# mLSTM branch of the projection phase: PSUM layout and PE/DVE hand-off for the in-block scores and the carried-state products

A Trainium2 kernel in raw Bass, reviewed for correctness before it was run.

## The reference

~~~python
import math
import jax
import jax.numpy as jnp
from jax import lax
D_MODEL = 1024
BATCH = 1
SEQ = 1024
DEPTH = 1
CHUNK = 64
Q_BLOCK = 128
HEAD_DIM = D_MODEL // 16
NEG_INF = -1e30
H_A = 4
H_IDX = 4
D_IDX = HEAD_DIM // 2
TOPK_MAX = 256
H_B = 4
CONV_K = 4
H_C = 4
N_PREV_CHUNKS = 8
MAX_REL_PAST = 128
N_REL = CHUNK + MAX_REL_PAST
H_D = 4
DQ_D = HEAD_DIM // 2
W_A = H_A * HEAD_DIM
W_B = H_B * HEAD_DIM
W_C = H_C * HEAD_DIM
W_D = H_D * 2 * DQ_D
W_BRANCH = W_A
N_BRANCH = 4
COL_SIZES = (W_A, W_A, W_A, H_IDX * D_IDX, D_IDX, H_IDX,
             W_B, W_B, W_B, H_B, H_B, W_B,
             W_C, W_C, W_C,
             W_D, W_D, W_D)
C_IN = sum(COL_SIZES)
N_GROUPS = 4
EXPERTS_PER_GROUP = 8
N_EXPERTS = N_GROUPS * EXPERTS_PER_GROUP
TOP_K_INNER = 2
F_EXPERT = D_MODEL // 2
MOE_BLOCK = 128
kernel_name = 'hybrid_gated_dsa_mlstm_band_diffattn_hmoe'
def rmsnorm(x, g, eps=1e-6):
    xf = x.astype(jnp.float32)
    y = xf * lax.rsqrt(jnp.mean(xf * xf, axis=-1, keepdims=True) + eps)
    return (y * g.astype(jnp.float32)).astype(x.dtype)
def head_rmsnorm(x, g):
    h, d = x.shape[-2:]
    return rmsnorm(x, g.reshape(h, d))
def chunk_visible(t_pos, s_pos):
    return (s_pos // CHUNK) <= (t_pos // CHUNK)
def causal_dwconv(x, w, b):
    k, c = w.shape
    y = lax.conv_general_dilated(x, w[:, None, :].astype(x.dtype), window_strides=(1,),
                                 padding=[(k - 1, 0)], dimension_numbers=('NWC', 'WIO', 'NWC'),
                                 feature_group_count=c)
    return y + b.astype(x.dtype)
def split_columns(proj):
    parts = []
    off = 0
    for sz in COL_SIZES:
        parts.append(proj[..., off:off + sz])
        off += sz
    return parts
def dsa_mixer(q, k, v, q_idx, k_idx, w_idx):
    b, s, h, dh = q.shape
    topk = min(TOPK_MAX, s // 4)
    nqb = s // Q_BLOCK
    s_pos = jnp.arange(s)
    k_idx32 = k_idx.astype(jnp.float32)
    def to_blocks(a):
        return jnp.moveaxis(a.reshape(b, nqb, Q_BLOCK, *a.shape[2:]), 1, 0)
    def gather_rows(a, idx):
        return jax.vmap(lambda ab, ib: ab[ib])(a, idx)
    def block(args):
        qb, qib, wib, blk = args
        t_pos = blk * Q_BLOCK + jnp.arange(Q_BLOCK)
        visible = chunk_visible(t_pos[:, None], s_pos[None, :])
        rel = jnp.maximum(jnp.einsum('bqhd,bsd->bqhs', qib.astype(jnp.float32), k_idx32), 0.0)
        score = jnp.einsum('bqhs,bqh->bqs', rel, wib.astype(jnp.float32))
        score = jnp.where(visible[None], score, NEG_INF)
        _, sel = lax.top_k(score, topk)
        sel_ok = chunk_visible(t_pos[None, :, None], sel)
        k_sel = gather_rows(k, sel)
        v_sel = gather_rows(v, sel)
        logits = jnp.einsum('bqhd,bqkhd->bhqk', qb, k_sel).astype(jnp.float32) * (dh ** -0.5)
        logits = jnp.where(sel_ok[:, None], logits, NEG_INF)
        p = jax.nn.softmax(logits, axis=-1).astype(v.dtype)
        return jnp.einsum('bhqk,bqkhd->bqhd', p, v_sel)
    out = lax.map(block, (to_blocks(q), to_blocks(q_idx), to_blocks(w_idx), jnp.arange(nqb)))
    return jnp.moveaxis(out, 0, 1).reshape(b, s, h, dh)
def mlstm_mixer(q, k, v, i_pre, f_pre, o_pre, norm_g):
    b, s, h, d = q.shape
    n_chunks = s // CHUNK
    def to_chunks(a):
        a = a.reshape(b, n_chunks, CHUNK, h, *a.shape[3:])
        return jnp.moveaxis(jnp.moveaxis(a, 1, 0), 3, 2)
    qc = to_chunks(q.astype(jnp.float32))
    kc = to_chunks(k.astype(jnp.float32) * (d ** -0.5))
    vc = to_chunks(v.astype(jnp.float32))
    ic = to_chunks(i_pre.astype(jnp.float32))
    lfc = to_chunks(jax.nn.log_sigmoid(f_pre.astype(jnp.float32)))
    causal = jnp.tril(jnp.ones((CHUNK, CHUNK), dtype=bool))
    def step(carry, xs):
        c_mat, n_vec, m = carry
        qt, kt, vt, it, lft = xs
        cum = jnp.cumsum(lft, axis=-1)
        dmat = cum[..., :, None] - cum[..., None, :] + it[..., None, :]
        dmat = jnp.where(causal, dmat, NEG_INF)
        m_inter = cum + m[..., None]
        m_t = jnp.maximum(m_inter, jnp.max(dmat, axis=-1))
        w = jnp.exp(dmat - m_t[..., None]) * jnp.einsum('bhtd,bhsd->bhts', qt, kt)
        inter = jnp.exp(m_inter - m_t)
        num = inter[..., None] * jnp.einsum('bhtk,bhvk->bhtv', qt, c_mat) + jnp.einsum('bhts,bhsv->bhtv', w, vt)
        den = inter * jnp.einsum('bhtk,bhk->bht', qt, n_vec) + jnp.sum(w, axis=-1)
        h_t = num / jnp.maximum(jnp.abs(den), jnp.exp(-m_t))[..., None]
        cum_end = cum[..., -1]
        g = cum_end[..., None] - cum + it
        m_new = jnp.maximum(cum_end + m, jnp.max(g, axis=-1))
        carry_scale = jnp.exp(cum_end + m - m_new)
        src = jnp.exp(g - m_new[..., None])
        c_new = carry_scale[..., None, None] * c_mat + jnp.einsum('bhs,bhsv,bhsk->bhvk', src, vt, kt)
        n_new = carry_scale[..., None] * n_vec + jnp.einsum('bhs,bhsk->bhk', src, kt)
        return (c_new, n_new, m_new), h_t
    init = (jnp.zeros((b, h, d, d), jnp.float32), jnp.zeros((b, h, d), jnp.float32),
            jnp.zeros((b, h), jnp.float32))
    _, hc = lax.scan(step, init, (qc, kc, vc, ic, lfc))
    hs = jnp.moveaxis(jnp.moveaxis(hc, 2, 3), 0, 1).reshape(b, s, h, d).astype(q.dtype)
    return jax.nn.sigmoid(o_pre) * head_rmsnorm(hs, norm_g)
def chunk_band_attention(q, k, v, rel_bias):
    b, s, h, d = q.shape
    n_chunks = s // CHUNK
    n_band = N_PREV_CHUNKS + 1
    qc = q.reshape(b, n_chunks, CHUNK, h, d)
    pad = ((0, 0), (N_PREV_CHUNKS, 0), (0, 0), (0, 0), (0, 0))
    kp = jnp.pad(k.reshape(b, n_chunks, CHUNK, h, d), pad)
    vp = jnp.pad(v.reshape(b, n_chunks, CHUNK, h, d), pad)
    band_idx = jnp.arange(n_chunks)[:, None] + jnp.arange(n_band)[None, :]
    kb = kp[:, band_idx].reshape(b, n_chunks, n_band * CHUNK, h, d)
    vb = vp[:, band_idx].reshape(b, n_chunks, n_band * CHUNK, h, d)
    band_ok = (jnp.arange(n_chunks)[:, None] - N_PREV_CHUNKS + jnp.arange(n_band)[None, :]) >= 0
    key_ok = jnp.repeat(band_ok, CHUNK, axis=1)
    dist = N_PREV_CHUNKS * CHUNK + jnp.arange(CHUNK)[:, None] - jnp.arange(n_band * CHUNK)[None, :]
    rel_id = jnp.clip(dist, -(CHUNK - 1), MAX_REL_PAST) + (CHUNK - 1)
    bias = rel_bias[:, rel_id].astype(jnp.float32)
    logits = jnp.einsum('bcihd,bcphd->bhcip', qc, kb).astype(jnp.float32) * (d ** -0.5) + bias[:, None]
    logits = jnp.where(key_ok[None, None, :, None, :], logits, NEG_INF)
    p = jax.nn.softmax(logits, axis=-1).astype(v.dtype)
    return jnp.einsum('bhcip,bcphd->bcihd', p, vb).reshape(b, s, h, d)
def diff_attention(q, k, v, lam_params, norm_g, lam_init):
    b, s, h, _, dq = q.shape
    lp = lam_params.astype(jnp.float32)
    lam = jnp.exp(jnp.sum(lp[0] * lp[1])) - jnp.exp(jnp.sum(lp[2] * lp[3])) + lam_init
    nqb = s // Q_BLOCK
    s_pos = jnp.arange(s)
    q_blocks = jnp.moveaxis(q.reshape(b, nqb, Q_BLOCK, h, 2, dq), 1, 0)
    def block(args):
        qb, blk = args
        t_pos = blk * Q_BLOCK + jnp.arange(Q_BLOCK)
        visible = chunk_visible(t_pos[:, None], s_pos[None, :])
        logits = jnp.einsum('bqhrd,bshrd->bhrqs', qb, k).astype(jnp.float32) * (dq ** -0.5)
        p = jax.nn.softmax(jnp.where(visible, logits, NEG_INF), axis=-1)
        a = (p[:, :, 0] - lam * p[:, :, 1]).astype(v.dtype)
        return jnp.einsum('bhqs,bshd->bqhd', a, v)
    out = lax.map(block, (q_blocks, jnp.arange(nqb)))
    out = jnp.moveaxis(out, 0, 1).reshape(b, s, h, v.shape[-1])
    return head_rmsnorm(out, norm_g) * (1.0 - lam_init)
def hier_moe(h, gw, gb, ew, eb, w1, w3, w2):
    b, s, d = h.shape
    t = b * s
    xt = h.reshape(t, d)
    g_logits = jnp.einsum('td,dg->tg', xt, gw).astype(jnp.float32) + gb.astype(jnp.float32)
    g_sel = jnp.argmax(g_logits, axis=-1)
    g_gate = jnp.take_along_axis(jax.nn.softmax(g_logits, axis=-1), g_sel[:, None], axis=1)
    e_logits = (jnp.einsum('td,de->te', xt, ew).astype(jnp.float32) + eb.astype(jnp.float32))
    e_logits = e_logits.reshape(t, N_GROUPS, EXPERTS_PER_GROUP)
    e_in_group = jnp.take_along_axis(e_logits, g_sel[:, None, None], axis=1)[:, 0]
    top_v, top_i = lax.top_k(e_in_group, TOP_K_INNER)
    gate = jax.nn.softmax(top_v, axis=-1) * g_gate
    n_assign = t * TOP_K_INNER
    eid = (g_sel[:, None] * EXPERTS_PER_GROUP + top_i).reshape(n_assign).astype(jnp.int32)
    tok = jnp.repeat(jnp.arange(t, dtype=jnp.int32), TOP_K_INNER)
    wt = gate.reshape(n_assign)
    order = jnp.argsort(eid)
    se = eid[order]
    counts = jnp.bincount(eid, length=N_EXPERTS)
    padded = (counts + MOE_BLOCK - 1) // MOE_BLOCK * MOE_BLOCK
    ends_pad = jnp.cumsum(padded)
    starts_pad = ends_pad - padded
    starts = jnp.cumsum(counts) - counts
    dest = starts_pad[se] + (jnp.arange(n_assign) - starts[se])
    n_rows = -(-(n_assign + N_EXPERTS * (MOE_BLOCK - 1)) // MOE_BLOCK) * MOE_BLOCK
    n_blocks = n_rows // MOE_BLOCK
    row_tok = jnp.zeros((n_rows,), jnp.int32).at[dest].set(tok[order])
    row_w = jnp.zeros((n_rows,), jnp.float32).at[dest].set(wt[order])
    block_e = jnp.minimum(jnp.searchsorted(ends_pad, jnp.arange(n_blocks) * MOE_BLOCK, side='right'),
                          N_EXPERTS - 1)
    xs = xt[row_tok].reshape(n_blocks, MOE_BLOCK, d)
    def expert_block(args):
        xb, e = args
        return (jax.nn.silu(xb @ w1[e]) * (xb @ w3[e])) @ w2[e]
    ys = lax.map(expert_block, (xs, block_e)).reshape(n_rows, d)
    out = jnp.zeros((t, d), h.dtype).at[row_tok].add((ys * row_w[:, None]).astype(h.dtype))
    return out.reshape(b, s, d)
def hybrid_layer(x, layer_idx, norm_mix_g, w_in, conv_w, conv_b, i_bias, f_bias, mnorm_g,
                 rel_bias, lam_p, dnorm_g, w_branch, w_gate, w_out, norm_ffn_g,
                 rgw, rgb, rew, reb, w1, w3, w2):
    b, s, d = x.shape
    h = rmsnorm(x, norm_mix_g)
    proj = jnp.einsum('bsd,dc->bsc', h, w_in)
    (qa, ka, va, qi, ki, wi, qb, kb, vb, ib, fb, ob, qc, kc, vc, qd, kd, vd) = split_columns(proj)
    y_a = dsa_mixer(qa.reshape(b, s, H_A, HEAD_DIM), ka.reshape(b, s, H_A, HEAD_DIM),
                    va.reshape(b, s, H_A, HEAD_DIM), qi.reshape(b, s, H_IDX, D_IDX), ki, wi)
    qk_b = jax.nn.silu(causal_dwconv(jnp.concatenate([qb, kb], axis=-1), conv_w, conv_b))
    y_b = mlstm_mixer(qk_b[..., :W_B].reshape(b, s, H_B, HEAD_DIM),
                      qk_b[..., W_B:].reshape(b, s, H_B, HEAD_DIM),
                      vb.reshape(b, s, H_B, HEAD_DIM), ib + i_bias, fb + f_bias,
                      ob.reshape(b, s, H_B, HEAD_DIM), mnorm_g)
    y_c = chunk_band_attention(qc.reshape(b, s, H_C, HEAD_DIM), kc.reshape(b, s, H_C, HEAD_DIM),
                               vc.reshape(b, s, H_C, HEAD_DIM), rel_bias)
    lam_init = 0.8 - 0.6 * math.exp(-0.3 * layer_idx)
    y_d = diff_attention(qd.reshape(b, s, H_D, 2, DQ_D), kd.reshape(b, s, H_D, 2, DQ_D),
                         vd.reshape(b, s, H_D, 2 * DQ_D), lam_p, dnorm_g, lam_init)
    branches = jnp.stack([y_a.reshape(b, s, W_BRANCH), y_b.reshape(b, s, W_BRANCH),
                          y_c.reshape(b, s, W_BRANCH), y_d.reshape(b, s, W_BRANCH)], axis=2)
    up = jnp.einsum('bsnw,nwd->bsnd', branches, w_branch)
    gates = jax.nn.sigmoid(jnp.einsum('bsd,de->bse', h, w_gate)).reshape(b, s, N_BRANCH, d)
    mixed = jnp.sum(gates * up, axis=2)
    x = x + jnp.einsum('bsd,de->bse', mixed, w_out)
    h2 = rmsnorm(x, norm_ffn_g)
    return x + hier_moe(h2, rgw, rgb, rew, reb, w1, w3, w2)
def setup_inputs(seed: int = 0) -> dict:
    key = jax.random.key(seed)
    ks = jax.random.split(key, 24)
    f32 = jnp.float32
    nl = DEPTH
    def nrm(k, shape, scale):
        return jax.random.normal(k, shape, f32) * scale
    return {
        'x': nrm(ks[0], (BATCH, SEQ, D_MODEL), 1.0),
        'norm_mix_g': 1.0 + nrm(ks[1], (nl, D_MODEL), 0.01),
        'w_in': nrm(ks[2], (nl, D_MODEL, C_IN), D_MODEL ** -0.5),
        'conv_w': nrm(ks[3], (nl, CONV_K, 2 * W_B), CONV_K ** -0.5),
        'conv_b': nrm(ks[4], (nl, 2 * W_B), 0.01),
        'mlstm_i_bias': nrm(ks[5], (nl, H_B), 0.1),
        'mlstm_f_bias': jnp.linspace(3.0, 6.0, H_B, dtype=f32)[None, :] + nrm(ks[6], (nl, H_B), 0.1),
        'mlstm_norm_g': 1.0 + nrm(ks[7], (nl, W_B), 0.01),
        'relpos_bias': nrm(ks[8], (nl, H_C, N_REL), 0.1),
        'diff_lambda': nrm(ks[9], (nl, 4, DQ_D), 0.1),
        'diff_norm_g': 1.0 + nrm(ks[10], (nl, W_D), 0.01),
        'w_branch': nrm(ks[11], (nl, N_BRANCH, W_BRANCH, D_MODEL), W_BRANCH ** -0.5),
        'w_gate': nrm(ks[12], (nl, D_MODEL, N_BRANCH * D_MODEL), D_MODEL ** -0.5),
        'w_out': nrm(ks[13], (nl, D_MODEL, D_MODEL), (N_BRANCH * D_MODEL) ** -0.5),
        'norm_ffn_g': 1.0 + nrm(ks[14], (nl, D_MODEL), 0.01),
        'router_group_w': nrm(ks[15], (nl, D_MODEL, N_GROUPS), D_MODEL ** -0.5),
        'router_group_b': nrm(ks[16], (nl, N_GROUPS), 0.01),
        'router_expert_w': nrm(ks[17], (nl, D_MODEL, N_EXPERTS), D_MODEL ** -0.5),
        'router_expert_b': nrm(ks[18], (nl, N_EXPERTS), 0.01),
        'expert_w1': nrm(ks[19], (nl, N_EXPERTS, D_MODEL, F_EXPERT), D_MODEL ** -0.5),
        'expert_w3': nrm(ks[20], (nl, N_EXPERTS, D_MODEL, F_EXPERT), D_MODEL ** -0.5),
        'expert_w2': nrm(ks[21], (nl, N_EXPERTS, F_EXPERT, D_MODEL), F_EXPERT ** -0.5),
        'final_norm_g': 1.0 + nrm(ks[22], (D_MODEL,), 0.01),
    }
def reference(x, norm_mix_g, w_in, conv_w, conv_b, mlstm_i_bias, mlstm_f_bias, mlstm_norm_g,
              relpos_bias, diff_lambda, diff_norm_g, w_branch, w_gate, w_out, norm_ffn_g,
              router_group_w, router_group_b, router_expert_w, router_expert_b,
              expert_w1, expert_w3, expert_w2, final_norm_g):
    for l in range(DEPTH):
        x = hybrid_layer(x, l, norm_mix_g[l], w_in[l], conv_w[l], conv_b[l], mlstm_i_bias[l],
                         mlstm_f_bias[l], mlstm_norm_g[l], relpos_bias[l], diff_lambda[l],
                         diff_norm_g[l], w_branch[l], w_gate[l], w_out[l], norm_ffn_g[l],
                         router_group_w[l], router_group_b[l], router_expert_w[l],
                         router_expert_b[l], expert_w1[l], expert_w3[l], expert_w2[l])
    return rmsnorm(x, final_norm_g)
_drawn_inputs = setup_inputs
def setup_inputs(seed=0):
    import zlib
    import numpy as np
    out = dict(_drawn_inputs(seed))
    spreads = {}
    factors = {'norm_mix_g': 2.824,
     'conv_b': 27.349,
     'mlstm_i_bias': 64.0,
     'mlstm_norm_g': 45.869,
     'relpos_bias': 8.0,
     'diff_lambda': 4.0,
     'diff_norm_g': 27.688,
     'router_group_b': 31.801,
     'router_expert_b': 11.526,
     'final_norm_g': 31.862,
     'norm_ffn_g': 5.579}
    for name, (base, spread) in spreads.items():
        noise = np.random.default_rng([zlib.crc32(name.encode()), seed]).standard_normal(out[name].shape)
        drawn = base * np.exp(spread * noise) if base else spread * noise
        out[name] = jnp.asarray(drawn.astype(out[name].dtype))
    for name, factor in factors.items():
        out[name] = (out[name] * factor).astype(out[name].dtype)
    return out
~~~

## The kernel before

This version passed the check below.

Parts that the change does not touch are left out, as marked.

~~~python
from contextlib import ExitStack
import concourse.bass as bass
from concourse import mybir
F32 = mybir.dt.float32
F32R = mybir.dt.float32r
I32 = mybir.dt.int32
U32 = mybir.dt.uint32
ALU = mybir.AluOpType
ACT = mybir.ActivationFunctionType
AX = mybir.AxisListType
P = 128
SEQ = 1024
DM = 1024
NT = SEQ // P
KC = DM // P
CH = 64
HD = 64
NH = 4
W = NH * HD
DI = 32
TOPK = 256
EPS = 1e-6
NEG = -1e30
TAKEN = -3e38
N_REL = 192
BAND = 640
GW = W + 3 * NH
NG, EG, NE = 4, 8, 32
FE = 512
FT = FE // P
CAP = 96
N_OV = (2 * SEQ - NE) // CAP
SLOTS = (NE + N_OV) * CAP
KB = 1024
T_QI, T_KI, T_QB, T_KB, T_QC, T_KC, T_QA, T_KA, T_QD, T_KD = 0, 1, 2, 4, 6, 8, 10, 12, 14, 16
NTT = 18
NGT = 4 * KC
def width(b):
    return (b + 1) * P
SEL_AT = {}
# ... lines 41 to 44 left out
SEL_COLS = _at
# ... lines 46 to 57 left out
def build(nc, a):
    ctx = ExitStack()
    with ctx:
        first = 16512
        ctx.enter_context(nc.sbuf_tensor("sbuf_room", [P, 207 * 256], F32))
# ... lines 63 to 65 left out
        def sem(name):
            return nc.alloc_semaphore(name=name)
# ... lines 68 to 70 left out
        def dram(name, shape, dt=F32):
            return nc.dram_tensor(name, shape, dt, kind="Internal").ap()
# ... lines 73 to 75 left out
        s.psum = ctx.enter_context(nc.psum_tensor("psum", [P, 8, 512], F32))
        s.ident = sb("ident", [P, P], 204)
        s.h_hi, s.h_lo = sb("h_hi", [P, KC, SEQ], 0, F32R), sb("h_lo", [P, KC, SEQ], 32, F32R)
        s.q1, s.k1, s.v1 = sb("q1", [P, 2, SEQ], 64), sb("k1", [P, 2, SEQ], 72), sb("v1", [P, NT, W], 80)
        s.vB = sb("vB", [P, NT, NH, HD + 1], 80)
        s.q2, s.k2, s.v2 = sb("q2", [P, 2, SEQ], 88.25), sb("k2", [P, 2, SEQ], 96.25), sb("v2", [P, NT, W], 104.25)
# ... lines 82 to 143 left out
        for handle in fresh:
            nc.release_semaphore(handle)
        numbers = [handle.num for handle in fresh]
        def fresh_sem(name):
            return nc.alloc_semaphore(name=name, num=numbers.pop(0))
# ... lines 149 to 209 left out
def project(nc, a, s):
# ... lines 211 to 231 left out
    kt = sb("kt", [P, NT, W], 147.25)
    wts = [sb(f"wts{i}", [P, NH, P], 147.25 + 2 * i) for i in range(2)]
    o_sum = sb("o_sum", [P, NH, HD + 1], 151.25)
    vw = sb("vw", [P, NT - 1, NH, HD + 1], 155.25)
    state = sb("state", [P, NT - 1, NH, HD + 1], 163.25)
    ex = [sb(f"ex{i}", [P, NH, P], 187.25 + 2 * i) for i in range(2)]
    ends = sb("ends", [P, 2, NT, NH], 201.25)
    decay = sb("decay", [P, 3, NT, NH], 201.5)
    inv = sb("inv_b", [P, NH], 205)
    sq = sb("sq_b", [P, NT * NH, HD], 155.25)
# ... lines 242 to 269 left out
    prep_ready, prep_taken = sem("prep_ready"), sem("prep_taken")
    step_ready, state_ready, b_arg = sem("step_ready"), sem("state_ready"), sem("b_arg")
    b_scores, b_exp, b_masked = sem("b_scores"), sem("b_exp"), sem("b_masked")
    b_weights, b_pv, b_normed = sem("b_weights"), sem("b_pv"), sem("b_normed")
    idx_blocks = list(range(2, NT))
    SPILLED = range(T_QC, T_QD)
    kept = {T_QB: s.q1, T_KB: s.k1, T_QD: s.q2, T_KD: s.k2}
    B_AT = T_QC + 2
    def heads_of(x):
        return x.rearrange("p (h d) -> p h d", d=HD + 1)
    def tile_home(i):
# ... lines 281 to 285 left out
    with nc.Block() as block:
# ... lines 287 to 337 left out
        def _(pool):
# ... lines 339 to 361 left out
            for b in range(NT):
                pool.wait_ge(b_exp, b + 1)
                e = ex[b % 2][:, :, :]
                pool.affine_select(out=e, in_=e, compare_op=ALU.is_ge, fill=0.0, base=0,
                                   pattern=[[0, NH], [1, P]], channel_multiplier=-1).then_inc(b_masked, 1)
        @block.scalar
        def _(act):
# ... lines 369 to 486 left out
            act.wait_ge(b_arg, 1)
            nc.scalar.activation(decay[:, :, :, :], decay[:, :, :, :], ACT.Exp).then_inc(prep_taken, 1)
            for i in range(T_QC, NTT):
                b = i - B_AT
                if 0 <= b < NT:
                    act.wait_ge(b_arg, b + 2)
                    nc.scalar.activation(ex[b % 2][:, :, :], ex[b % 2][:, :, :], ACT.Exp).then_inc(b_exp, 1)
                if b == NT:
                    act.wait_ge(squares_summed, 1)
# ... lines 496 to 501 left out
        def _(dve):
# ... lines 503 to 590 left out
                    silu(n - 1)
                s.split_low(dve, T_QB + n + 2)
                convolve(n)
                s.select(link, 4)
            silu(3)
            dve.wait_ge(loads_in, 48)
            for k in range(2):
                ins = nc.vector.tensor_tensor_reduce(out=s.lam_in[:, 2 * k, :], in0=s.lam_in[:, 2 * k, :],
                                                     in1=s.lam_in[:, 2 * k + 1, :], scale=1.0, scalar=0.0,
                                                     op0=ALU.mult, op1=ALU.add, accum_out=s.lam[:, k:k + 1])
            ins.then_inc(lam_ready, 1)
            s.select(link, 34)
            dve.wait_ge(prep_ready, 1)
            link(nc.vector.tensor_copy(ends[:, :, :, :].rearrange("p k t h -> p (k t h)"),
                                       psum[:, 3, 0:2 * NT * NH]))
            link(nc.vector.memset(decay[:, 1:3, 0, :], 0.0))
            nc.vector.tensor_tensor(decay[:, 0, :, :], s.a_tok[:, :, :], ends[:, 0, :, :], ALU.add)
            nc.vector.tensor_tensor(decay[:, 1, 1:NT, :], ends[:, 1, 1:NT, :], ends[:, 0, 0:NT - 1, :],
                                    ALU.subtract)
            nc.vector.tensor_tensor(decay[:, 2, 1:NT, :], ends[:, 0, 1:NT, :], ends[:, 0, 0:NT - 1, :],
                                    ALU.subtract).then_inc(b_arg, 1)
            s.select(link, 8)
            def b_exponent(b):
                if b == 0:
                    dve.wait_ge(neg_in, 16)
                if b >= 2:
                    dve.wait_ge(b_weights, b - 1)
                link(nc.vector.tensor_tensor(ex[b % 2][:, :, :], negb[:, b, :, :],
                                             s.a_tok[:, b, :].unsqueeze(2).to_broadcast([P, NH, P]), ALU.add))
                nc.vector.tensor_scalar(ex[b % 2][:, :, :], ex[b % 2][:, :, :], 0.0, None,
                                        ALU.min).then_inc(b_arg, 1)
            def b_norm(b):
                dve.wait_ge(b_pv, b + 1)
                o = o_sum[:, :, :]
                own = heads_of(psum[:, 3, 0:NH * (HD + 1)])
                if b:
                    link(nc.vector.scalar_tensor_tensor(
                        out=o, in0=heads_of(psum[:, 2, 0:NH * (HD + 1)]), scalar=HD ** -0.5,
                        in1=decay[:, 1, b, :].unsqueeze(2).to_broadcast([P, NH, HD + 1]),
                        op0=ALU.mult, op1=ALU.mult))
                    link(nc.vector.tensor_tensor(o, o, own, ALU.add))
                else:
                    o = own
                link(nc.vector.tensor_tensor(inv[:, :], o[:, :, HD], s.enm[:, b, :], ALU.max))
                link(nc.vector.scalar_tensor_tensor(out=inv[:, :], in0=o[:, :, HD], scalar=-1.0,
                                                    in1=inv[:, :], op0=ALU.mult, op1=ALU.max))
                link(nc.vector.reciprocal(inv[:, :], inv[:, :]))
                nc.vector.tensor_tensor(
                    s.q1[:, :, b * P:(b + 1) * P].rearrange("p c (h d) -> p c h d", d=HD),
                    o[:, :, 0:HD].rearrange("p (c h) d -> p c h d", c=2),
                    inv[:, :].rearrange("p (c h) -> p c h", c=2).unsqueeze(3).to_broadcast([P, 2, 2, HD]),
                    ALU.mult).then_inc(b_normed, 1)
                dve.wait_ge(b_normed, b + 1)
            dve.wait_ge(prep_taken, NT // 2 + 1)
            nc.vector.tensor_tensor(vw[:, :, :, :], s.vB[:, 0:NT - 1, :, :],
                                    decay[:, 0, 0:NT - 1, :].unsqueeze(3).to_broadcast([P, NT - 1, NH, HD + 1]),
                                    ALU.mult).then_inc(state_ready, 1)
            s.split_low(dve, T_QC + 2)
            for b in range(NT - 1):
                dve.wait_ge(step_ready, b + 1)
                step = heads_of(psum[:, b % 4, 0:NH * (HD + 1)])
                if b:
                    link(nc.vector.tensor_tensor(state[:, b, :, :], state[:, b - 1, :, :],
                                                 decay[:, 2, b, :].unsqueeze(2).to_broadcast([P, NH, HD + 1]),
                                                 ALU.mult))
                    ins = nc.vector.tensor_tensor(state[:, b, :, :], state[:, b, :, :], step, ALU.add)
                else:
                    ins = nc.vector.tensor_copy(state[:, b, :, :], step)
                ins.then_inc(state_ready, 1)
                dve.wait_ge(state_ready, b + 2)
            for k in range(2):
                dve.wait_ge(v_stored[k], 32 * NT // 2)
            for i in range(B_AT, NTT):
                b = i - B_AT
                if 0 < b <= NT:
                    b_norm(b - 1)
                if b < NT:
                    b_exponent(b)
                heads = s.q1[:, :, :].rearrange("p c (n d) -> p (c n) d", d=HD)
                if b == NT:
                    link(nc.vector.tensor_tensor(sq[:, :, :], heads, heads, ALU.mult))
                    nc.vector.tensor_reduce(out=ms[:, :], in_=sq[:, :, :], axis=AX.X, op=ALU.add
                                            ).then_inc(squares_summed, 1)
                s.split_low(dve, i + 1)
                if b < NT:
                    s.select(link, 5)
                elif b == NT:
                    dve.wait_ge(roots, 1)
                    link(nc.vector.reciprocal(ms[:, :], ms[:, :]))
                    link(nc.vector.tensor_tensor(heads, heads, ms[:, :].unsqueeze(2).to_broadcast([P, NT * NH, HD]),
                                                 ALU.mult))
                else:
                    dve.wait_ge(gain_ready, 1)
                    yy = s.q1[:, :, :].rearrange("p c (t n) -> p c t n", n=P)
                    nc.vector.tensor_tensor(yy, yy, s.oB[:, :, :].rearrange("p t (c n) -> p c t n", c=2),
                                            ALU.mult).then_inc(s.y_ready, 1)
                    dve.wait_ge(lam_ready, 2)
                    link(nc.vector.tensor_tensor(s.lam[:, 4:5], s.lam[:, 3:4], s.lam[:, 2:3], ALU.subtract))
                    link(nc.vector.tensor_scalar(s.lam[:, 4:5], s.lam[:, 4:5], -0.2, None, ALU.add))
                if b < NT:
                    dve.wait_ge(b_scores, 2 * b + 2)
                    dve.wait_ge(b_masked, b + 1)
                    if b >= 2:
                        dve.wait_ge(b_pv, b - 1)
                    nc.vector.scalar_tensor_tensor(out=wts[b % 2][:, :, :].rearrange("p h n -> p (h n)"),
                                                   in0=psum[:, 1, :], scalar=HD ** -0.5,
                                                   in1=ex[b % 2][:, :, :].rearrange("p h n -> p (h n)"),
                                                   op0=ALU.mult, op1=ALU.mult).then_inc(b_weights, 1)
                s.select(link, 6 if b < NT else 2)
        @block.tensor
        def _(pe):
            pe.wait_ge(ident_ready, 2)
            def tok_part(n, bank, cols, w_hi, w_lo, first, count):
                t = n % NT
                for i in range(first, first + count):
                    k, r = i // 3, i % 3
                    x, w = ((s.h_hi, w_hi), (s.h_hi, w_lo), (s.h_lo, w_hi))[r]
                    ins = nc.tensor.matmul(psum[:, bank, 0:cols], x[:, k, t * P:(t + 1) * P], w[:, k, 0:cols],
                                           start=(i == 0), stop=(i == 3 * KC - 1))
                if first + count == 3 * KC:
                    ins.then_inc(tok_ready, 1)
            def turn(t):
                pe.wait_ge(normed, t + 1)
                for q in range(2):
                    n = 2 * t + q
                    if n >= 4:
                        pe.wait_ge(h_low, n - 3)
                    for c in range(4):
                        ins = nc.tensor.transpose(psum[:, n % 4, c * P:(c + 1) * P],
                                                  xs[:, t, (4 * q + c) * P:(4 * q + c + 1) * P], s.ident[:, :])
                    ins.then_inc(xT_ready, 1)
            turn(0)
            for t in range(NT):
                if t + 1 < NT:
                    turn(t + 1)
                if t == 0:
                    pe.wait_ge(w12_low, 2)
                pe.wait_ge(h_low, 2 * t + 2)
                if t >= 4:
                    pe.wait_ge(tok_taken, t - 3)
                tok_part(t, 4 + t % 4, GW, w12_hi, w12_lo, 0, 3 * KC)
            pe.wait_ge(tok_taken, NT)
            for g in range(2):
                for t in range(NT):
                    ins = nc.tensor.transpose(psum[0:NH, 4 + 2 * g + t // 4, (t % 4) * P:(t % 4 + 1) * P],
                                              s.g12[:, t, NH * (g + 1):NH * (g + 2)], s.ident[:, :])
                ins.then_inc(gate_rows, 1)
            def head(x, h, b):
                r = HD * (h % 2)
                return x[r:r + HD, h // 2, b * P:(b + 1) * P]
            def b_ends():
                pe.wait_ge(tok_taken, 3 * NT)
                for g in range(NH):
                    nc.tensor.matmul(psum[:, 3, g:NT * NH:NH], s.sel4[:, g, :], s.negm[:, P - 1:SEQ:P],
                                     start=True, stop=True)
                for t in range(NT):
                    ins = nc.tensor.transpose(psum[:, 3, (NT + t) * NH:(NT + t + 1) * NH],
                                              s.negm[:, t * P:(t + 1) * P], s.ident[0:NH, 0:NH])
                ins.then_inc(prep_ready, 1)
            def b_keys(n):
                if n == 0:
                    pe.wait_ge(conv_done, 4)
                if n >= 2:
                    pe.wait_ge(prep_taken, n - 1)
                for q in range(4):
                    b, c = 2 * n + q // 2, q % 2
                    ins = nc.tensor.transpose(psum[:, n % 2, q * P:(q + 1) * P],
                                              s.k1[:, c, b * P:(b + 1) * P], s.ident[:, :])
                ins.then_inc(prep_ready, 1)
            def b_step(b):
                pe.wait_ge(state_ready, max(1, b - 2))
                for c in range(2):
                    ins = nc.tensor.matmul(psum[:, b % 4, 2 * c * (HD + 1):2 * (c + 1) * (HD + 1)],
                                           kt[:, b, c * P:(c + 1) * P],
                                           vw[:, b, 2 * c:2 * c + 2, :].rearrange("p h d -> p (h d)"),
                                           start=True, stop=True)
                ins.then_inc(step_ready, 1)
            def b_score(b, odd):
                if odd:
                    pe.wait_ge(b_scores, 2 * b + 1)
                elif b:
                    pe.wait_ge(b_weights, b)
                else:
                    pe.wait_ge(state_ready, NT)
                for h in (odd, odd + 2):
                    ins = nc.tensor.matmul(psum[:, 1, h * P:(h + 1) * P], head(s.k1, h, b), head(s.q1, h, b),
                                           start=True, stop=True)
                ins.then_inc(b_scores, 1)
            def b_off(b, odd):
                if odd:
                    pe.wait_ge(step_ready, NT - 1 + b)
                else:
                    pe.wait_ge(b_normed, b)
                for h in (odd, odd + 2):
                    ins = nc.tensor.matmul(psum[:, 2, h * (HD + 1):(h + 1) * (HD + 1)], head(s.q1, h, b),
                                           state[HD * odd:HD * odd + HD, b - 1, h, :], start=True, stop=True)
                if not odd:
                    ins.then_inc(step_ready, 1)
            def b_own(b):
                pe.wait_ge(b_weights, b + 1)
                if b:
                    pe.wait_ge(b_normed, b)
                for h in range(NH):
                    ins = nc.tensor.matmul(psum[:, 3, h * (HD + 1):(h + 1) * (HD + 1)],
                                           wts[b % 2][:, h, :], s.vB[:, b, h, :], start=True, stop=True)
                ins.then_inc(b_pv, 1)
            def b_part(i, p):
                b = i - B_AT
                if i == T_QC:
                    if p == 0:
                        b_ends()
                    elif p <= NT // 2:
                        b_keys(p - 1)
                elif i == T_QC + 1:
                    if 2 <= p < 5:
                        b_step(2 * p - 4)
                        b_step(2 * p - 3)
                    elif p == 5:
                        b_step(6)
                elif 0 <= b < NT:
                    if p == 0:
                        b_score(b, 0)
                    elif p == 1:
                        b_score(b, 1)
                    elif p < 4 and b:
                        b_off(b, p - 2)
                    elif p == 4:
                        b_own(b)
            def tile(i, bank):
                pe.wait_ge(s.w_low_done, i + 1)
                for h in range(2):
                    for k in range(KC):
                        at = h * KC + k - 1
                        if i >= T_QC and at >= 0 and at % 3 == 0 and at <= 12:
                            b_part(i, at // 3)
                        if i == T_QC + 1 and at == 14:
                            b_part(i, 5)
                        for r, (w, x) in enumerate(((s.w_hi[i % 2], s.h_hi), (s.w_hi[i % 2], s.h_lo),
                                                    (s.w_lo[i % 2], s.h_hi))):
                            ins = nc.tensor.matmul(psum[:, bank + h, :], w[:, k, :], x[:, k, h * 512:(h + 1) * 512],
                                                   start=(k == 0 and r == 0), stop=(k == KC - 1 and r == 2))
                ins.then_inc(s.w_used, 1)
            for i in range(2):
                tile(i, 2 * i)
            pe.wait_ge(idx_proj_taken, 4)
            pe.wait_ge(soft_ready, 1)
            n = 0
            for b in idx_blocks:
                wd = width(b)
                for h in range(0, NH, 2):
                    if n >= 2:
                        pe.wait_ge(idx_taken, n)
                    for c0 in range(0, wd, 512):
                        c1 = min(wd, c0 + 512)
                        for g in range(2):
                            row = DI * (h + g)
                            ins = nc.tensor.matmul(psum[:, 4 + 2 * g + c0 // 512, 0:c1 - c0],
                                                   idx_qk[row:row + DI, 0, b * P:(b + 1) * P],
                                                   idx_qk[row:row + DI, 1, c0:c1], start=True, stop=True)
                            if c1 == wd:
                                ins.then_inc(idx_ready, 1)
                    if n == 0:
# ... lines 853 to 867 left out
            def proj(i):
                if i == T_QB:
                    pe.wait_ge(idx_taken, 24)
                elif i == T_QB + 1:
                    pe.wait_ge(gate_cols_taken, 2)
                else:
# ... lines 874 to 883 left out
def attend(nc, a, s):
# ... lines 885 to 893 left out
    s.yA = sb("yA", [P, 2, SEQ], 112.25)
    out_of = {"C": s.q1, "A": s.yA}
    q_of = {"B": s.q1, "D": s.q2, "C": s.q1, "A": s.q2}
    k_of = {"B": s.k1, "D": s.k2, "C": s.k1, "A": s.k2}
    gainD, lam = s.gainD, s.lam
    stat = sb("stat", [P, 4, 8], 205.125)
# ... lines 900 to 916 left out
    NB = NT * NH
    Y_AT = {"D": 10, "C": 16}
# ... lines 919 to 921 left out
    NU = len(units)
# ... lines 923 to 945 left out
    for g in groups:
        if not isinstance(g[0], str):
            _m += 1
            pv_after[g[0]] = _m
    copied_by = {g[0]: i + 1 for i, g in enumerate(groups) if isinstance(g[0], str)}
    BURST = 3 * KC
# ... lines 952 to 967 left out
    def by_head(x):
        return x.rearrange("p (c h) -> p c h", c=2).unsqueeze(3).to_broadcast([P, 2, 2, HD])
    with nc.Block() as block:
        @block.sync
        def _(sp):
# ... lines 973 to 984 left out
            for k in range(2 * NGT):
# ... lines 986 to 991 left out
                if k in range(16, 30, 2):
                    at = NE + (k - 16) // 2 * N_OV // 7
                    sp.wait_ge(zeros_ready, 1)
                    sp.dma_start(s.ys[at * CAP:(at + N_OV // 7) * CAP, :].rearrange("(b p) n -> p b n", p=CAP),
                                 zeros[:, :].unsqueeze(1).to_broadcast([CAP, N_OV // 7, DM])).then_inc(zeros_stored, 16)
                if k == 9:
                    sp.dma_start(bias[:, :, :], bass.AP(s.shifted.tensor, P - 1,
# ... lines 999 to 1031 left out
        def _(act):
# ... lines 1033 to 1068 left out
            for u in range(NB + 1):
                if u < NB:
                    kind, b, h = units[u]
                    wd = keys(kind, b)[1] * P
                    prev = before(u, bufs)
                    if prev is not None:
                        act.wait_ge(pt_ready, ready_after[prev])
                    if h == 0 and u // NH >= 2:
# ... lines 1077 to 1123 left out
        def _(dve):
# ... lines 1125 to 1159 left out
            def masked(u):
# ... lines 1161 to 1164 left out
                if kind == "C":
                    dve.wait_ge(band_ready, 1)
                    add = bias[:, h, BAND - wd:BAND]
                elif b < 2:
                    dve.wait_ge(mask_ready, 1)
                    add = mask01[:, b * P:b * P + wd]
# ... lines 1171 to 1181 left out
            def more(u):
                heads = q_of["D"][:, :, :].rearrange("p c (n d) -> p (c n) d", d=HD)
                h = u % NH
                if u == NB + 2:
                    link(nc.vector.tensor_tensor(sq[:, :, :], heads, heads, ALU.mult))
                elif u == NB + 3:
                    nc.vector.tensor_reduce(out=ms[:, :], in_=sq[:, :, :], axis=AX.X, op=ALU.add
                                            ).then_inc(squares_summed, 1)
                elif u == NB + 8:
                    dve.wait_ge(roots, 1)
                    link(nc.vector.reciprocal(ms[:, :], ms[:, :]))
                    link(nc.vector.tensor_tensor(heads, heads, ms[:, :].unsqueeze(2).to_broadcast([P, NT * NH, HD]),
                                                 ALU.mult))
                elif u == NB + 9:
                    yy = q_of["D"][:, :, :].rearrange("p c (t n) -> p c t n", n=P)
                    nc.vector.tensor_tensor(yy, yy, gainD[:, :].rearrange("p (c n) -> p c n", c=2).unsqueeze(2)
                                            .to_broadcast([P, 2, NT, P]), ALU.mult).then_inc(y_ready, 1)
                else:
# ... lines 1200 to 1227 left out
        def _(pe):
            def head(x, h, t0, n):
                r = HD * (h % 2)
                return x[r:r + HD, h // 2, t0 * P:(t0 + n) * P]
            def score(first, count):
# ... lines 1233 to 1241 left out
                for c0 in range(0, nk * P, 512):
                    c1 = min(nk * P, c0 + 512)
                    for u, r, slot in places:
                        h, prev = units[u][2], before(u, slots)
                        if c0 == 0 and prev is not None:
                            if units[prev][0] == "D":
                                pe.wait_ge(exp_done, n_exp[prev] + (r + 1 if kind == "D" else 2))
# ... lines 1249 to 1257 left out
                        ins = nc.tensor.matmul(psum[:, 2 * slot + c0 // 512, 0:c1 - c0],
                                               q[row:row + rows, h // 2, b * P - q0:(b + 1) * P - q0],
                                               k[row:row + rows, h // 2, k0 * P + c0 - q0:k0 * P + c1 - q0],
                                               start=True, stop=True)
                        if c1 == nk * P:
                            ins.then_inc(scores_ready, 1)
# ... lines 1264 to 1316 left out
            def pair(i):
# ... lines 1318 to 1327 left out
                gate(gates_before(u) + part, part)
                if not groups[i][3]:
                    for r in range(2):
                        pe.wait_ge(pt_copied, i + 2 + r - 1)
# ... lines 1332 to 1375 left out
def mix(nc, a, s):
    sb, sem, psum = s.sb, s.sem, s.psum
    order = "BDCA"
    raw = {"A": s.yA, "B": s.yT_again[0], "C": s.q1, "D": s.yT_again[1]}
    y_hi = {n: sb("y_hi" + n, [P, 2, SEQ], 8 * i, F32R) for i, n in enumerate(order)}
    y_lo = {n: sb("y_lo" + n, [P, 2, SEQ], 32 + 8 * i, F32R) for i, n in enumerate(order)}
    wb = s.wb
    wb_lo, wb_hi = s.wb_lo, s.wb_hi
    NG_IN = 5
# ... lines 1385 to 1545 left out
def route(nc, a, s):
# ... lines 1547 to 1555 left out
    EARLY = 6
# ... lines 1557 to 1608 left out
    def gpsimd(pool):
# ... lines 1610 to 1614 left out
        pool.memset(ones[:, :], 1.0).then_inc(const_ready, 1)
        exact = dict(allow_small_or_imprecise_dtypes=True)
        pool.iota(iota_e[:, :], pattern=[[1, NE]], base=0, channel_multiplier=0, **exact)
        pool.iota(iota_r[:, :], pattern=[[-1, NE]], base=NE, channel_multiplier=0, **exact)
# ... lines 1619 to 1664 left out
    def vector(dve):
# ... lines 1666 to 1693 left out
        def choose(t):
# ... lines 1695 to 1707 left out
            link(nc.vector.tensor_tensor(e1[:, :].rearrange("p (g e) -> p g e", g=NG),
                                         lge.rearrange("p (g e) -> p g e", g=NG),
                                         og[:, :].unsqueeze(2).to_broadcast([P, NG, EG]), ALU.add))
            first(e1[:, :], NE, col(3), col(1))
            link(nc.vector.tensor_scalar(hot[:, 0, t, :], t2[:, :], col(1), None, ALU.is_equal))
# ... lines 1713 to 1717 left out
            if t == EARLY - 1:
                ins.then_inc(settled, 1)
            elif t == NT - 1:
                ins.then_inc(assigned, 1)
            else:
# ... lines 1723 to 1733 left out
        def place(n, t0, t1):
# ... lines 1735 to 1741 left out
            for k in range(2):
                ins = nc.vector.tensor_tensor(hot_c[:, k, t0:t1, :],
                                              iota_c[:, :].unsqueeze(1).to_broadcast([P, t1 - t0, CAP]),
                                              asg[:, 0, k, t0:t1].unsqueeze(2).to_broadcast([P, t1 - t0, CAP]),
                                              ALU.is_equal)
            ins.then_inc(hot_ready, 1)
        def numbers(t0, t1):
            for k in range(2):
                ins = nc.vector.tensor_tensor(picked[:, k, t0:t1, :], hot[:, k, t0:t1, :],
                                              iota_e[:, :].unsqueeze(1).to_broadcast([P, t1 - t0, NE]), ALU.mult)
            link(ins)
            link(nc.vector.tensor_reduce(out=asg[:, 1, :, t0:t1], in_=picked[:, :, t0:t1, :], axis=AX.X,
                                         op=ALU.add))
        dve.wait_ge(rw_in, 48)
        nc.vector.tensor_tensor(rw[:, :, :], rw[:, :, :],
                                gain_col[:, :].unsqueeze(2).to_broadcast([P, KC, NG + NE]), ALU.mult
                                ).then_inc(rw_scaled, 1)
        dve.wait_ge(const_ready, 4)
# ... lines 1760 to 1799 left out
    def tensor(pe):
        def positions(t0, t1):
            at = psum[:, 7, t0 * NE:t1 * NE]
            nc.tensor.matmul(at, triu[:, :], both[:, t0:t1, :].rearrange("p t e -> p (t e)"), start=True, stop=False)
            nc.tensor.matmul(at, ones[:, :], cum[:, t0:t1, :].rearrange("p t e -> p (t e)"), start=False,
                             stop=True).then_inc(pos_ready, 1)
        def project_out(t, h, ks):
            if t >= 2 and ks[0] == 0:
# ... lines 1808 to 1873 left out
        pe.wait_ge(totalled, 1)
        nc.tensor.matmul(psum[:, 4, 0:NE], ones[:, :], tot[:, :], start=True, stop=True).then_inc(counted, 1)
        pe.wait_ge(hot_ready, 2)
        tokens(EARLY, NT).then_inc(hot_used, 1)
    return Engines(sync=sync, gpsimd=gpsimd, scalar=scalar, vector=vector, tensor=tensor)
def experts(nc, a, s):
# ... lines 1880 to 1890 left out
    MORE = (SEQ - 1) // CAP
# ... lines 1892 to 1897 left out
    OVER = 3
# ... lines 1899 to 1910 left out
    UP, Y = 4, 6
    Y_END = 0
    hT_of = {False: (hT_hi, hT_lo), True: (xT_hi[0], xT_lo[0])}
    def hi_a(j, q):
        return w_hi[(6 * j + q) % 4][:, :].rearrange("p (c m n) -> p c m n", c=2, m=2)
# ... lines 1916 to 1948 left out
    def overflow(eng, body, before=None):
        eng.wait_ge(ov_set, 1)
        blocks = eng.value_load(s.ov_i[0:1, 1, 0:1], min_val=0, max_val=N_OV)
        with eng.If(blocks > 0):
            if before is not None:
                before()
            with eng.Fori(0, N_OV) as b:
# ... lines 1956 to 1958 left out
    def sync(sp):
        def refill(i, j, up, down):
# ... lines 1961 to 1964 left out
            if down:
                for q in range(2):
                    sp.wait_ge(b_used, i * 4 + (2 * j - 6 + q + 1))
                    s.load_b(sp, i * 2 + (j - 1), 1 - j, q)
        refill(1, 0, True, False)
        refill(1, 1, True, True)
        with sp.Fori(2, NE // 2) as i:
            for j in range(2):
                refill(i, j, True, True)
        refill(NE // 2, 0, False, True)
        def before():
            sp.wait_ge(ov_table, 1)
# ... lines 1977 to 2014 left out
    def tensor(pe):
        def up(i, j, q):
            pe.wait_ge(a_low, i * 8 + (4 * j + q + 1))
            for c in range(2):
                k = 2 * q + c
                for x, w in ((xT_hi[j], hi_a(j, q)), (xT_hi[j], wa_lo[j][q]), (xT_lo[j], hi_a(j, q))):
                    for m in range(2):
                        ins = nc.tensor.matmul(psum[0:CAP, UP + m, :], x[:, k, :], w[:, c, m, :],
                                               start=(k == 0 and x is xT_hi[j] and w is not wa_lo[j][q]),
                                               stop=(k == KC - 1 and x is xT_lo[j]))
            ins.then_inc(a_used, 1)
        def down(i, j, first, halves=range(2), end=False):
            t_hi, t_lo = hT_of[end]
            at = Y_END if end else Y
            for q in halves:
                if q == 0:
                    pe.wait_ge(hT_low, i * 2 + (j + 1))
                    if not (first or end):
                        pe.wait_ge(y_taken, i * 2 + j)
                pe.wait_ge(b_low, i * 4 + (2 * j + q + 1))
# ... lines 2035 to 2043 left out
        def body(i, j, start, last):
# ... lines 2045 to 2049 left out
            up(i, j, 1)
            if not last:
                pe.wait_ge(xg_in[1 - j], i * 16 + (16 + 16 * j))
                x_transposes(1 - j).then_inc(xT_ready, 1)
            up(i, j, 2)
            up(i, j, 3)
            if not start:
                down(i if j else i - 1, 1 - j, isinstance(i, int) and i * 2 + j == 1, range(1 if last else 2))
            pe.wait_ge(hid_ready, i * 2 + (j + 1))
# ... lines 2059 to 2061 left out
        loop(pe, body)
        down(NE // 2 - 1, 1, False, end=True)
        def before():
            pe.wait_ge(y_taken, NE)
# ... lines 2066 to 2090 left out
    def scalar(act):
        def high_a(i, j, q, used=None):
            act.wait_ge(s.wa_in[j][q], i * 16 + 16)
            if used is not None:
                sem_, value = used
                act.wait_ge(sem_, value)
# ... lines 2097 to 2106 left out
        def x_high(i, j, first):
            act.wait_ge(xT_ready, i * 2 + (j + 1))
            if not first:
                act.wait_ge(a_used, i * 8 + (4 * j - 4))
            nc.scalar.activation(x_flat(xT_hi[j]), x_banks(), ACT.Copy).then_inc(xT_high, 1)
        def y_out(i, j, first, end=False):
            act.wait_ge(b_used, i * 4 + (2 * j + 2))
            if not first:
                act.wait_ge(y_stored[j], i * 16)
            nc.scalar.activation(yo[j][:, :], y_banks(end).rearrange("p a b -> p (a b)"),
# ... lines 2117 to 2119 left out
        def body(i, j, start, last):
            early = isinstance(i, int) and i == 0
            late = isinstance(i, int) and i == NE // 2 - 1
            if start:
                act.wait_ge(s.tok_ready, 1)
                for q in range(1, 3):
                    high_a(0, 0, q)
                x_high(0, 0, True)
                high_a(0, 0, 3)
                x_high(0, 1, True)
                high_a(0, 1, 0, (a_used, 3))
            ni, nj = (i, 1) if j == 0 else (i + 1, 0)
            act.wait_ge(a_used, i * 8 + (4 * j + 4))
            if not start:
                act.wait_ge(hid_ready, i * 2 + j)
            nc.scalar.activation(act_[:, :], psum[0:CAP, UP, :], ACT.Sigmoid).then_inc(glu_ready, 1)
            if not last:
                high_a(ni, nj, 1, (a_used, i * 8 + (4 * j + 4)))
                high_a(ni, nj, 2, None if start else (b_used, i * 4 + (2 * j - 2 + 1)))
# ... lines 2139 to 2174 left out
    def vector(dve):
# ... lines 2176 to 2273 left out
        def before():
# ... lines 2275 to 2278 left out
            nc.vector.tensor_tensor(over_b[:, :, :],
                                    late["b"][:, NE:NE + N_OV + 1].unsqueeze(1).to_broadcast(wide),
                                    line(5).unsqueeze(2).to_broadcast(wide), ALU.is_equal).then_inc(over_hot, 1)
            dve.wait_ge(over_hot, 1)
            for k in range(2):
# ... lines 2284 to 2393 left out
def kernel(**inputs):
# ... lines 2395 to 2400 left out
    aps = {n: nc.dram_tensor(n, v.shape, mybir.dt.from_np(v.dtype), kind="ExternalInput").ap()
           for n, v in arrays.items()}
    aps["out"] = nc.dram_tensor("out", (SEQ, DM), F32, kind="ExternalOutput").ap()
# ... lines 2404 to 2407 left out
~~~

## The change

The change splits the mLSTM heads over two PSUM banks, even heads in bank 0 and odd heads in bank 1. Matmuls that use the lower and upper 64 rows of the PE array then never share a bank and can run side by side. Scores take columns 0:256 of each bank and the carried-state products take columns 256:386. All eight matmuls are issued at one point of the projection tile, and the two waits that used to separate even from odd heads are dropped. The vector engine reads each bank with its own strided instruction.

~~~diff
--- before.py
+++ after.py
@@ -623,12 +623,14 @@
                 dve.wait_ge(b_pv, b + 1)
                 o = o_sum[:, :, :]
                 own = heads_of(psum[:, 3, 0:NH * (HD + 1)])
                 if b:
-                    link(nc.vector.scalar_tensor_tensor(
-                        out=o, in0=heads_of(psum[:, 2, 0:NH * (HD + 1)]), scalar=HD ** -0.5,
-                        in1=decay[:, 1, b, :].unsqueeze(2).to_broadcast([P, NH, HD + 1]),
-                        op0=ALU.mult, op1=ALU.mult))
+                    for r in range(2):
+                        ins = nc.vector.scalar_tensor_tensor(
+                            out=o_sum[:, r:NH:2, :], in0=heads_of(psum[:, r, 2 * P:2 * P + 2 * (HD + 1)]),
+                            scalar=HD ** -0.5, in1=decay[:, 1, b, r:NH:2].unsqueeze(2).to_broadcast([P, 2, HD + 1]),
+                            op0=ALU.mult, op1=ALU.mult)
+                    link(ins)
                     link(nc.vector.tensor_tensor(o, o, own, ALU.add))
                 else:
                     o = own
                 link(nc.vector.tensor_tensor(inv[:, :], o[:, :, HD], s.enm[:, b, :], ALU.max))
@@ -691,12 +693,14 @@
                     dve.wait_ge(b_scores, 2 * b + 2)
                     dve.wait_ge(b_masked, b + 1)
                     if b >= 2:
                         dve.wait_ge(b_pv, b - 1)
-                    nc.vector.scalar_tensor_tensor(out=wts[b % 2][:, :, :].rearrange("p h n -> p (h n)"),
-                                                   in0=psum[:, 1, :], scalar=HD ** -0.5,
-                                                   in1=ex[b % 2][:, :, :].rearrange("p h n -> p (h n)"),
-                                                   op0=ALU.mult, op1=ALU.mult).then_inc(b_weights, 1)
+                    for r in range(2):
+                        ins = nc.vector.scalar_tensor_tensor(
+                            out=wts[b % 2][:, r:NH:2, :],
+                            in0=psum[:, r, 0:2 * P].rearrange("p (j n) -> p j n", n=P), scalar=HD ** -0.5,
+                            in1=ex[b % 2][:, r:NH:2, :], op0=ALU.mult, op1=ALU.mult)
+                    ins.then_inc(b_weights, 1)
                 s.select(link, 6 if b < NT else 2)
         @block.tensor
         def _(pe):
             pe.wait_ge(ident_ready, 2)
@@ -764,29 +768,24 @@
                                            kt[:, b, c * P:(c + 1) * P],
                                            vw[:, b, 2 * c:2 * c + 2, :].rearrange("p h d -> p (h d)"),
                                            start=True, stop=True)
                 ins.then_inc(step_ready, 1)
-            def b_score(b, odd):
-                if odd:
-                    pe.wait_ge(b_scores, 2 * b + 1)
-                elif b:
+            def b_score(b):
+                if b:
                     pe.wait_ge(b_weights, b)
                 else:
                     pe.wait_ge(state_ready, NT)
-                for h in (odd, odd + 2):
-                    ins = nc.tensor.matmul(psum[:, 1, h * P:(h + 1) * P], head(s.k1, h, b), head(s.q1, h, b),
-                                           start=True, stop=True)
-                ins.then_inc(b_scores, 1)
-            def b_off(b, odd):
-                if odd:
-                    pe.wait_ge(step_ready, NT - 1 + b)
-                else:
-                    pe.wait_ge(b_normed, b)
-                for h in (odd, odd + 2):
-                    ins = nc.tensor.matmul(psum[:, 2, h * (HD + 1):(h + 1) * (HD + 1)], head(s.q1, h, b),
-                                           state[HD * odd:HD * odd + HD, b - 1, h, :], start=True, stop=True)
-                if not odd:
-                    ins.then_inc(step_ready, 1)
+                for h in range(NH):
+                    ins = nc.tensor.matmul(psum[:, h % 2, h // 2 * P:(h // 2 + 1) * P], head(s.k1, h, b),
+                                           head(s.q1, h, b), start=True, stop=True)
+                    if h >= 2:
+                        ins.then_inc(b_scores, 1)
+            def b_off(b):
+                pe.wait_ge(b_normed, b)
+                for h in range(NH):
+                    odd, at = h % 2, 2 * P + h // 2 * (HD + 1)
+                    nc.tensor.matmul(psum[:, odd, at:at + HD + 1], head(s.q1, h, b),
+                                     state[HD * odd:HD * odd + HD, b - 1, h, :], start=True, stop=True)
             def b_own(b):
                 pe.wait_ge(b_weights, b + 1)
                 if b:
                     pe.wait_ge(b_normed, b)
@@ -807,14 +806,12 @@
                         b_step(2 * p - 3)
                     elif p == 5:
                         b_step(6)
                 elif 0 <= b < NT:
-                    if p == 0:
-                        b_score(b, 0)
-                    elif p == 1:
-                        b_score(b, 1)
-                    elif p < 4 and b:
-                        b_off(b, p - 2)
+                    if p == 1:
+                        b_score(b)
+                        if b:
+                            b_off(b)
                     elif p == 4:
                         b_own(b)
             def tile(i, bank):
                 pe.wait_ge(s.w_low_done, i + 1)
~~~

## The check

The check is the build for the chip, then a run in the instruction-level simulator with its race detector on. The run must end, and the outputs must be finite and agree with the reference within bounds. The ways it can end:

A. it passes
B. a data race: two accesses to the same memory (SBUF, PSUM or DRAM) that nothing orders, a PSUM bank conflict among them
C. a semaphore race: a wait that different increments can meet, or an increment or clear that is not ordered with a wait and can change what the wait sees
D. deadlock or hang: instructions wait on each other for ever, whether the build finds the cycle, the simulator stops, or the run times out
E. NaN or inf turns up in an output or on the way
F. wrong values: finite, but they differ from the reference by more than the check allows
G. a read of memory that was never written or still holds another tile's data, or an access out of bounds
H. the build refuses the kernel: no space, an operand or instruction that the hardware rules do not allow, or a check of the builder such as low-precision accumulation
I. the chip stops the program with an error

## The review, before the run

**Layout and indices.** These are safe.
- `b_score` puts head h in bank `h % 2` at column `h // 2 * P`. DVE reads `psum[:, r, 0:2 * P]` as two rows of 128 into `wts[b % 2][:, r:NH:2, :]`, which are heads r and r+2.
- `b_off` uses `at = 2 * P + h // 2 * (HD + 1)`, so it fills columns 256:386 of 512. The read `2 * P:2 * P + 2 * (HD + 1)` matches, and so does `decay[:, 1, b, r:NH:2]`.
- Each DVE instruction has one PSUM input. Numerics do not change.

**Row tiles on the PE.** Even heads use rows 0–63 and write only bank 0. Odd heads use rows 64–127 and write only bank 1. Dropping the old even/odd waits is therefore sound.

**Semaphore counts.**
- `b_scores` gets two increments per block, at h = 2 and h = 3. The wait `2 * b + 2` needs both.
- `step_ready` loses its extra increments, and the remaining visible waits stop at 7.
- `b_weights` is raised on the second of two in-order DVE instructions. This is a pattern the kernel already uses.
- No cycle appears. `b_off(b)` needs `b_normed >= b`, which needs `b_pv >= b`, which `b_own(b-1)` raises in the previous tile.

**Bank 0 as a new home.** `b_step(4)` was its last visible user. `b_score(0)` waits `state_ready >= NT` (1 + 7 = 8), so every step has been read. The interleaving with `b_step` implies that projection tiles sit in banks 4–7; the lines that choose the bank are not shown.

**Byte-level reuse.** This is safe.
- `b_score(b)` waits for `b_weights >= b`, the last read of the score columns.
- `b_off(b)` waits for `b_normed >= b`, the last read of the state-product columns.
- DVE reads the new state products after `b_pv >= b + 1`. That comes from `b_own(b)`, a full-row matmul issued later on the PE.

**Bank-level ordering.** This deserves the least trust. Scores and state products used to live in banks 1 and 2; they now share banks 0 and 1. Each wait above covers its own columns only as far as the list above has checked it; what it covers of the other columns in the bank has to be checked again.

1. `b_off(b)` against the weights read of block b.
   - The PE raises `b_scores` at h = 2 and 3, then goes straight to `b_off(b)`, which writes columns 256:386.
   - DVE reads columns 0:256 of the same banks after `b_scores >= 2b+2`, `b_masked` and `b_pv >= b-1`. Its latest earlier wait on this chain is `b_pv >= b`, raised by `b_own(b-1)`.
   - None of these follows `b_off(b)`. The `b_normed >= b` wait holds the PE back but does not hold DVE.
   - With b = 1, DVE may read at `b_scores = 4` while the four `b_off(1)` matmuls are still writing. If DVE is already parked on that wait, they overlap directly.

2. `b_score(b)` against `b_norm(b-1)`.
   - `b_score(b)` waits only for `b_weights >= b`. DVE raises that before `s.select(link, 6 ...)`, and only afterwards runs `b_norm(b-1)`, which reads columns 256:386.
   - With b = 2, the PE may write bank 0 as soon as `b_weights = 2`, while DVE still has to read block 1's state products from bank 0. `b_normed >= 2` is checked only afterwards, in `b_off`.

The Trainium skill's page "PSUM — Partial Sum Buffer" says a TensorE write and a VectorE read in one bank and 32-partition quadrant collide even on disjoint columns. It also says semaphores should guard PSUM by bank and quadrant, not by address. All 128 partitions are used here, so no quadrant separates the two engines. Elsewhere the visible code treats a bank as one resource; `tok_part`, `b_keys` and `b_step` all wait for the earlier reader of the bank.

`start=True` on a score matmul clears the bank's written bits but not its data, so the state products keep their values. The old four-head bank relied on the same behaviour. Wrong values are thus less likely than a reported conflict. A pass needs a detector that compares bytes only, or looks only at accesses that overlap in time.

A repair would make `b_score(b)` wait for `b_normed >= b` and make the weights read wait for the end of `b_off(b)`. Moving the state products to other banks is the alternative.

Chances: A 0.29, B 0.62, C 0.02, D 0.02, E 0.01, F 0.02, G 0.01, H 0.01, I 0.00.

Forecast: B

## The result

The version failed with a data race.

~~~text
PsumBankConflict: PSUM bank conflict (core 0): DVE READ(psum) and the earlier PE WRITE(psum) both use PSUM bank 0, partitions 0-31, and nothing orders them: the earlier instruction is PE instruction #1213 and engine DVE is only synchronized with PE instructions through #1210. Two engines may not access one 2048-byte PSUM bank within the same 32-partition quadrant at the same time, reads included and whether or not their bytes overlap (here partitions 0-127 on PE and 0-127 on DVE): the bank is one single-ported RAM per partition and the hardware does not arbitrate. On trn2 the NEFF runs to completion and NRT reports TRAINIUM_NC_ERROR_TYPE_PSUM_COLLISION (NRT_EXEC_COMPLETED_WITH_ERR, code 1004), a colliding read can return corrupted data and a colliding Activation or DVE write is mostly dropped; measured for every pairing of a PE write, an Activation read or write and a DVE read or write in one block, clean across quadrants and across banks. Order the two with a semaphore wait, or put them on different banks. (neuron-cc's scheduler fences such pairs, in a pass concourse does not run; Tile serializes the accesses to each PSUM bank.)
Prior Instruction I-2873 :  PE Matmult out=[dt.float32@psum_set+321:[[4096, 128], [1, 65]]] in=[dt.float32@state_113_set+130:[[1820, 64], [1, 65]], dt.float32@q1_52_set+1152:[[2048, 64], [1, 128]]] start_tensor_calc=True stop_tensor_calc=True tile_size=(64, 128) tile_position=(0, 0) 
Current Instruction I-1221 : DVE TensorScalarPtr wait:S[b_masked]>=2 out=[dt.float32@wts1_110_set:[[512, 128], [256, 2], [1, 128]]] in=[dt.float32@psum_set:[[4096, 128], [1, 256]], 0.125, dt.float32@ex1_115_set:[[512, 128], [256, 2], [1, 128]]] op0=AluOpType.mult reverse0=False op1=AluOpType.mult reverse1=False apply_transpose=False is_tensor_scalar_addr=False is_scalar_tensor_tensor=True is_tensor_tensor_scan=False negate_second_output=False 
~~~

## The repair

A later version passed the same check. Against the failing version:

~~~diff
--- before.py
+++ after.py
@@ -802,21 +802,21 @@
                         b_keys(p - 1)
                 elif i == T_QC + 1:
                     if 2 <= p < 5:
                         b_step(2 * p - 4)
                         b_step(2 * p - 3)
                     elif p == 5:
                         b_step(6)
                 elif 0 <= b < NT:
                     if p == 1:
-                        b_score(b)
                         if b:
                             b_off(b)
+                        b_score(b)
                     elif p == 4:
                         b_own(b)
             def tile(i, bank):
                 pe.wait_ge(s.w_low_done, i + 1)
                 for h in range(2):
                     for k in range(KC):
                         at = h * KC + k - 1
                         if i >= T_QC and at >= 0 and at % 3 == 0 and at <= 12:
                             b_part(i, at // 3)
~~~

## Why

The tool names bank 0. Its two instructions can be tied to loop trips from the printed offsets.

**The PE write.** `psum_set+321` is 256 + 65, which is `at = 2 * P + h // 2 * (HD + 1)` with `h // 2 = 1`. The bank is 0, so h is 2. `state_113_set+130` is 2 × 65, so h = 2 and `b - 1 = 0`. `q1_52_set+1152` is 1024 + 128, again block 1. The writer is the h = 2 matmul of `b_off(1)`.

**The DVE read.** It carries `b_masked >= 2`, uses `wts1` and `ex1`, and reads 256 columns from the start of bank 0. It is the r = 0 weights instruction of block 1.

The order of events in the failing version for b = 1:

1. `b_score(1)` issues four matmuls. Those for h = 2 and h = 3 raise `b_scores`, to 3 and 4.
2. `b_off(1)` follows at once. It waits only `b_normed >= 1` and raises nothing.
3. DVE waits `b_scores >= 4`, `b_masked >= 2` and, only from b = 2 on, `b_pv >= b - 1`. It then reads `psum[:, 0, 0:2 * P]`.

None of DVE's waits needs anything that the PE issues in `b_off(1)` or later: `b_scores` comes from the matmuls before it, and `b_masked` from GpSimd. The tool's numbers fit. If #1210 is the h = 3 score, and only matmuls lie between, then the state products for h = 0, 1, 2 are #1211, #1212 and #1213, the last being the reported one.

The cause is the move of scores and state products into the same two banks. Before, scores were in bank 1 and state products in bank 2, so a read of the scores could run beside `b_off`. Their columns are still disjoint (0:256 and 256:386), but the conflict is judged by bank and 32-partition quadrant.

The repair swaps two calls: `b_off(b)` now comes before `b_score(b)`. The `b_scores` increments then sit behind the state products in PE order. The Trainium skill's page "TensorE: Matmul & The Clock Gate" says matmuls start and end in program order, so `b_scores >= 2b+2` now also means that `b_off(b)` has finished.

The swap also closes a second gap in the visible code, which the run never reached. In the failing version `b_score(2)` waited only `b_weights >= 2`, while DVE's `b_norm(1)`, still to come, reads columns 256:386 of the same banks. Now `pe.wait_ge(b_normed, b)` stands before the score matmuls as well, so `b_norm(b-1)` has finished its reads. Block 1 has no such pair, because `b_norm(0)` reads only bank 3.

The new order adds no cycle. `b_normed >= b` needs `b_pv >= b`, which `b_own(b-1)` raises earlier in PE order.

This is a cure and not a silencing: the accesses are ordered by waits that cover the whole bank. The strided DVE instructions, the column layout, the `b_scores` increments and the dropped `step_ready` increments are unchanged in the passing version, so none of them is a fault in itself.

The evidence does not settle whether the two accesses overlapped in simulated time; the message says only that nothing orders them. No run shows the second gap on its own.

## On a chip

It would do harm on a chip whenever the two accesses overlap in time: by the Trainium skill's page "PSUM — Partial Sum Buffer", a PE write and a VectorE read in one bank and quadrant raise `PSUM_COLLISION` even at disjoint columns, and the colliding read mostly returns wrong data. In the code DVE's wait on `b_scores` is met just as the PE goes on to `b_off`, so overlap is possible but depends on how late DVE arrives. No run of this kernel on a chip is shown.

## The review in hindsight

The review was right, and its first suspicion is the reported pair down to the trip: "With b = 1, DVE may read at `b_scores = 4` while the four `b_off(1)` matmuls are still writing."

The deciding step was not to rest on the byte-level check, which passes, but to ask the question again per bank: "what it covers of the other columns in the bank has to be checked again." It then listed what DVE had waited for and found that "None of these follows `b_off(b)`." It also saw that `b_normed` holds the PE and not DVE.

Its second suspicion, `b_score(b)` against `b_norm(b-1)`, is closed by the same swap, though the run stopped before it could be reported.

Its proposed repair, two further orderings, asks for the same two relations that the swapped calls give without a new semaphore.

## What to carry to other kernels

When a change packs two PSUM results into one bank, list every reader and writer of that bank again and check each pair on different engines, and each pair of PE writes from different row tiles, whatever their columns. A wait that was enough when each result had its own bank may now cover only some of the accesses. An increment on a matmul says nothing of the matmuls issued after it, so if the reader waits for a matmul's increment, that increment belongs on the last matmul that writes the bank before that read, or on a later matmul. Check also that the next write to the bank waits for every earlier read of it.
